# A change to a kernel

A Trainium2 kernel in Tile for eight cores. Each change is traced through the code before it is run; then its result is given, and at the end why.

## The reference

~~~python
import jax, jax.numpy as jnp
from jax import lax
import numpy as np
D_MODEL = 2048
BATCH = 1
SEQ = 512
DEPTH = 1
CHUNK = 64
N_PREV = 8
N_BAND = N_PREV + 1
MEM_LEN = 256
HEAD_DIM = 128
W_A = 512
CONV_WIDTH = 3
H_B = 8
W_B = H_B * HEAD_DIM
H_M = 4
W_M = H_M * HEAD_DIM
N_BRANCH = 3
MAX_REL = 256
EPS = 1e-6
SPLIT_SIZES = (W_A, W_A, W_A, W_A,
               W_B, W_B, W_B, W_B,
               W_M, W_M,
               D_MODEL, D_MODEL, D_MODEL)
N_IN = sum(SPLIT_SIZES)
kernel_name = "hybrid_gated_conv_chunkattn_memory"
def rms_norm(x, g):
    xf = x.astype(jnp.float32)
    y = xf * lax.rsqrt(jnp.mean(xf * xf, axis=-1, keepdims=True) + EPS)
    return (y * g.astype(jnp.float32)).astype(x.dtype)
def short_conv_mixer(b, c, xin, conv_w):
    u = c * xin
    s = u.shape[1]
    up = jnp.pad(u, ((0, 0), (CONV_WIDTH - 1, 0), (0, 0)))
    y = up[:, 0:s] * conv_w[0]
    for tap in range(1, CONV_WIDTH):
        y = y + up[:, tap:tap + s] * conv_w[tap]
    return b * y
def relative_bias(rel_table):
    j = jnp.arange(N_BAND, dtype=jnp.int32)[:, None, None]
    iq = jnp.arange(CHUNK, dtype=jnp.int32)[None, :, None]
    ik = jnp.arange(CHUNK, dtype=jnp.int32)[None, None, :]
    rel = (N_PREV - j) * CHUNK + iq - ik
    idx = jnp.clip(rel, -MAX_REL, MAX_REL) + MAX_REL
    bias = rel_table[idx]
    return jnp.transpose(bias, (3, 1, 0, 2))[:, None]
def chunk_band_attention(q, k, v, q_g, k_g, rel_table):
    bsz, s, h, dh = q.shape
    nc = s // CHUNK
    q = rms_norm(q, q_g) * (dh ** -0.5)
    k = rms_norm(k, k_g)
    qc = q.reshape(bsz, nc, CHUNK, h, dh)
    pad = ((0, 0), (N_PREV, 0), (0, 0), (0, 0), (0, 0))
    kp = jnp.pad(k.reshape(bsz, nc, CHUNK, h, dh), pad)
    vp = jnp.pad(v.reshape(bsz, nc, CHUNK, h, dh), pad)
    scores = jnp.stack([jnp.einsum('bnqhd,bnkhd->bhnqk', qc, kp[:, j:j + nc])
                        for j in range(N_BAND)], axis=4).astype(jnp.float32)
    scores = scores + relative_bias(rel_table).astype(jnp.float32)
    valid = (jnp.arange(nc)[:, None] - N_PREV + jnp.arange(N_BAND)[None, :]) >= 0
    scores = jnp.where(valid.reshape(1, 1, nc, 1, N_BAND, 1), scores, -1e30)
    p = jax.nn.softmax(scores.reshape(bsz, h, nc, CHUNK, N_BAND * CHUNK), axis=-1)
    p = p.reshape(bsz, h, nc, CHUNK, N_BAND, CHUNK).astype(v.dtype)
    out = jnp.einsum('bhnqk,bnkhd->bnqhd', p[:, :, :, :, 0], vp[:, 0:nc])
    for j in range(1, N_BAND):
        out = out + jnp.einsum('bhnqk,bnkhd->bnqhd', p[:, :, :, :, j], vp[:, j:j + nc])
    return out.reshape(bsz, s, h * dh)
def memory_attention(q, mk, mv, q_g, k_g):
    bsz, s, h, dh = q.shape
    q = rms_norm(q, q_g) * (dh ** -0.5)
    mk = rms_norm(mk, k_g)
    sc = jnp.einsum('bshd,bmhd->bhsm', q, mk).astype(jnp.float32)
    p = jax.nn.softmax(sc, axis=-1).astype(mv.dtype)
    return jnp.einsum('bhsm,bmhd->bshd', p, mv).reshape(bsz, s, h * dh)
def setup_float32(seed: int = 0) -> dict:
    key = jax.random.key(0)
    ks = jax.random.split(key, 20)
    f32 = jnp.float32
    nrm = lambda k, shape, scale: jax.random.normal(k, shape, f32) * scale
    return {
        "x": nrm(ks[0], (BATCH, SEQ, D_MODEL), 1.0),
        "mem": nrm(ks[1], (BATCH, MEM_LEN, D_MODEL), 1.0),
        "norm_g": 1.0 + nrm(ks[2], (DEPTH, D_MODEL), 0.02),
        "w_in": nrm(ks[3], (DEPTH, D_MODEL, N_IN), D_MODEL ** -0.5),
        "b_gate": nrm(ks[4], (DEPTH, N_BRANCH, D_MODEL), 0.02),
        "conv_w": nrm(ks[5], (DEPTH, CONV_WIDTH, W_A), CONV_WIDTH ** -0.5),
        "q_norm_g": 1.0 + nrm(ks[6], (DEPTH, HEAD_DIM), 0.02),
        "k_norm_g": 1.0 + nrm(ks[7], (DEPTH, HEAD_DIM), 0.02),
        "rel_table": nrm(ks[8], (DEPTH, 2 * MAX_REL + 1, H_B), 0.5),
        "mem_norm_g": 1.0 + nrm(ks[9], (DEPTH, D_MODEL), 0.02),
        "w_mem_kv": nrm(ks[10], (DEPTH, D_MODEL, 2 * W_M), D_MODEL ** -0.5),
        "mq_norm_g": 1.0 + nrm(ks[11], (DEPTH, HEAD_DIM), 0.02),
        "mk_norm_g": 1.0 + nrm(ks[12], (DEPTH, HEAD_DIM), 0.02),
        "w_branch_a": nrm(ks[13], (DEPTH, W_A, D_MODEL), W_A ** -0.5),
        "w_branch_b": nrm(ks[14], (DEPTH, W_B, D_MODEL), W_B ** -0.5),
        "w_branch_m": nrm(ks[15], (DEPTH, W_M, D_MODEL), W_M ** -0.5),
        "w_out": nrm(ks[16], (DEPTH, D_MODEL, D_MODEL), (2.0 * DEPTH * D_MODEL) ** -0.5),
    }
def reference_float32(x, mem, norm_g, w_in, b_gate, conv_w, q_norm_g, k_norm_g, rel_table,
              mem_norm_g, w_mem_kv, mq_norm_g, mk_norm_g, w_branch_a, w_branch_b,
              w_branch_m, w_out):
    bsz, s, _ = x.shape
    offsets = np.cumsum(SPLIT_SIZES)[:-1].tolist()
    for l in range(DEPTH):
        h = rms_norm(x, norm_g[l])
        proj = h @ w_in[l]
        (a_b, a_c, a_x, a_z, q, k, v, b_z, mq, m_z,
         g_a, g_b, g_m) = jnp.split(proj, offsets, axis=-1)
        ya = short_conv_mixer(a_b, a_c, a_x, conv_w[l]) * jax.nn.silu(a_z)
        ya = ya @ w_branch_a[l]
        yb = chunk_band_attention(q.reshape(bsz, s, H_B, HEAD_DIM),
                                  k.reshape(bsz, s, H_B, HEAD_DIM),
                                  v.reshape(bsz, s, H_B, HEAD_DIM),
                                  q_norm_g[l], k_norm_g[l], rel_table[l])
        yb = (yb * jax.nn.silu(b_z)) @ w_branch_b[l]
        mkv = rms_norm(mem, mem_norm_g[l]) @ w_mem_kv[l]
        mk, mv = jnp.split(mkv, 2, axis=-1)
        ym = memory_attention(mq.reshape(bsz, s, H_M, HEAD_DIM),
                              mk.reshape(bsz, MEM_LEN, H_M, HEAD_DIM),
                              mv.reshape(bsz, MEM_LEN, H_M, HEAD_DIM),
                              mq_norm_g[l], mk_norm_g[l])
        ym = (ym * jax.nn.silu(m_z)) @ w_branch_m[l]
        merged = (jax.nn.sigmoid(g_a + b_gate[l, 0]) * ya
                  + jax.nn.sigmoid(g_b + b_gate[l, 1]) * yb
                  + jax.nn.sigmoid(g_m + b_gate[l, 2]) * ym)
        x = x + merged @ w_out[l]
    return x
_drawn_inputs = setup_float32
def setup_float32(seed=0):
    import zlib
    import numpy as np
    out = dict(_drawn_inputs(seed))
    spreads = {}
    factors = {'norm_g': 5.846,
     'b_gate': 8.0,
     'q_norm_g': 64.0,
     'k_norm_g': 64.0,
     'rel_table': 35.968,
     'mem_norm_g': 64.0,
     'mq_norm_g': 64.0,
     'mk_norm_g': 64.0}
    for name, (base, spread) in spreads.items():
        noise = np.random.default_rng([zlib.crc32(name.encode()), seed]).standard_normal(out[name].shape)
        drawn = base * np.exp(spread * noise) if base else spread * noise
        out[name] = __import__('jax').numpy.asarray(drawn.astype(out[name].dtype))
    for name, factor in factors.items():
        out[name] = (out[name] * factor).astype(out[name].dtype)
    return out
def setup_inputs():
    return {k: jnp.asarray(v).astype(jnp.bfloat16) for k, v in setup_float32(0).items()}
def reference(**inputs):
    out = reference_float32(**{k: v.astype(jnp.float32) for k, v in inputs.items()})
    return jax.tree.map(lambda v: v.astype(jnp.bfloat16), out)
~~~

## The kernel

This version passes the check below.

~~~python
from contextlib import ExitStack
import numpy as np
import ml_dtypes
from concourse import mybir
import concourse.bass as bass
from concourse.libnrt import get_dma_mask_from_physical, PhysicalAddress
from concourse.replica_groups import logical_to_physical_core_id
BF = mybir.dt.bfloat16
F32 = mybir.dt.float32
ACT = mybir.ActivationFunctionType
OP = mybir.AluOpType
AX = mybir.AxisListType
NCORE = 8
D = 2048
S = 512
KC = 16
DH = 128
EPS = 1e-6
WARM = 26
def input_shard_spec():
    allc = ("core_a", "core_b", "hbm")
    return {
        "mem": (None, "hbm", None),
        "b_gate": (None, None, allc),
        "conv_w": (None, None, allc),
        "rel_table": (None, None, allc),
        "w_branch_a": (None, None, allc),
        "w_branch_b": (None, None, allc),
        "w_branch_m": (None, None, allc),
        "w_out": (None, None, allc),
    }
def rank0_of(arm):
    phys = logical_to_physical_core_id(arm.logical - arm.logical % NCORE, arm.node_id_4)
    return PhysicalAddress.from_phys(phys, node_id=arm.node_id_4), get_dma_mask_from_physical(arm.pa.phys, phys)
def kernel(tc, ins, outs):
    nc = tc.nc
    out = outs[0]
    groups = [list(range(NCORE))]
    ident_d = nc.inline_tensor(np.eye(128).astype(ml_dtypes.bfloat16), name="ident_bf")
    ident4_d = nc.inline_tensor(np.eye(128).astype(np.float32), name="ident_f32")
    with (
        ExitStack() as ctx,
        tc.sbuf_pool(name="cst", bufs=1) as cst,
        tc.sbuf_pool(name="wk", bufs=2) as wk,
        tc.psum_pool(name="ps", bufs=1) as ps,
        tc.tile_pool(name="dr", bufs=1, space=bass.MemoryType.DRAM) as dr,
    ):
        def T(shape, name, dt=BF, tag=None):
            return cst.tile(shape, dt, name=name, tag=tag or name)
        def W2(shape, name):
            return wk.tile(shape, F32, name=name, tag="t2k", bufs=5)
        PE, AC, DV, PL = mybir.EngineType.PE, mybir.EngineType.Activation, mybir.EngineType.DVE, mybir.EngineType.Pool
        ctx.enter_context(tc.manual_schedule(engines={PE, AC, DV, PL}))
        nhalf = cst.tile([128, 4], F32, name="nhalf")
        nc.vector.memset(nhalf[:], -0.5)
        def rsqrt(o, i):
            nc.gpsimd.tensor_tensor(out=o, in0=i, in1=nhalf[:, 0:o.shape[1]], op=OP.pow)
        def mm(shape=(128, 512), dt=F32):
            return ps.tile(list(shape), dt, name="mm", tag="mm", bufs=6)
        def tp():
            return ps.tile([128, 1024], BF, name="tp", tag="tp", bufs=2)
        ident = T([128, 128], "ident")
        ones = T([128, 128], "ones")
        identf = T([128, 128], "identf", F32)
        xs = T([128, 4, D], "xs")
        xraw = T([128, KC, S], "xraw")
        xT = T([128, KC, S], "xT")
        wg = [T([128, KC, 256], "wg%d" % j) for j in range(2)]
        wqkv = T([128, KC, 4, 128], "wqkv")
        wa = T([128, KC, 4, 64], "wa")
        wm = T([128, KC, 2, 128], "wm")
        wkv = T([128, KC, 2, 128], "wkv")
        mem = T([128, D], "mem")
        wba = T([128, 4, 256], "wba")
        wbb = T([128, 8, 256], "wbb")
        wbm = T([128, 4, 256], "wbm")
        xres = T([128, 4, 256], "xres")
        smx = T([32, 128], "smx")
        smr = T([16, 128], "smr")
        bias = T([128, S], "bias")
        gath_b = T([128, 8, S], "gath_b")
        gath_a = T([128, 8, S], "gath_a")
        gath_m = T([128, 8, 256], "gath_m")
        gath_kv = T([128, 8, 384], "gath_kv")
        sy = nc.sync
        w_in = ins["w_in"]
        def kview(ap):
            return ap.rearrange("(k p) c -> p k c", p=128)
        sy.dma_start(out=ident[:], in_=ident_d[:])
        for h in range(2):
            sy.dma_start(out=xs[:, 0, 1024 * h:1024 * h + 1024], in_=ins["x"][0, 0:128, 1024 * h:1024 * h + 1024])
        sy.dma_start(out=xs[:, 1, :], in_=ins["x"][0, 128:256, :])
        nc.scalar.dma_start(out=smx[0:16, :], in_=ins["norm_g"][0, :].rearrange("(k p) -> k p", p=128))
        nc.scalar.dma_start(out=smx[16:32, :], in_=ins["mem_norm_g"][0, :].rearrange("(k p) -> k p", p=128))
        rel = ins["rel_table"]
        relr = wk.tile([1, 513], BF, name="relr", tag="t2k", bufs=5)
        extr = wk.tile([1, 640], BF, name="extr", tag="t2k", bufs=5)
        nc.vector.memset(smr[:], 0.0)
        nc.vector.memset(ones[:], 1.0)
        nc.vector.memset(extr[:, 639:640], 0.0)
        nc.gpsimd.dma_start(out=relr[:], in_=rel[0, :, :].rearrange("r o -> o r"))
        for i, nm in enumerate(["q_norm_g", "k_norm_g", "mq_norm_g", "mk_norm_g"]):
            nc.gpsimd.dma_start(out=smr[i:i + 1, :], in_=ins[nm][:, :])
        nc.gpsimd.dma_start(out=smr[4:10, :], in_=ins["b_gate"][0, :, :].rearrange("j (b p) -> (j b) p", p=128))
        nc.gpsimd.dma_start(out=smr[10:13, 0:64], in_=ins["conv_w"][0, :, :])
        flip_d = nc.inline_tensor(np.eye(128)[::-1].copy().astype(ml_dtypes.bfloat16), name="flip_bf")
        flip = T([128, 128], "flip")
        pid = nc.partition_id(engines=[mybir.EngineType.SP, mybir.EngineType.Pool, DV, AC])
        pidv = pid
        half = pidv % 2
        def load_gate(j, eng=sy, step=8):
            for q in range(0, KC, step):
                eng.dma_start(out=wg[j][:, q:q + step, :],
                              in_=kview(w_in[0, 128 * q:128 * (q + step), bass.ds(pid * 256 + 7168 + 2048 * j, 256)]))
        load_gate(0, step=4)
        for t in range(2, 4):
            sy.dma_start(out=xs[:, t, :], in_=ins["x"][0, 128 * t:128 * t + 128, :])
        load_gate(1)
        def load_seg(dst, k0, k1, off):
            sy.dma_start(out=dst[:, k0:k1], in_=kview(w_in[0, 128 * k0:128 * k1, off]))
        for s_ in range(3):
            load_seg(wqkv[:, :, s_, :], 0, 16, bass.ds(pid * 128 + 2048 + 1024 * s_, 128))
        sy.dma_start(out=mem[:], in_=ins["mem"][0, :, :])
        for s_ in range(2):
            sy.dma_start(out=wkv[:, :, s_, :],
                         in_=kview(ins["w_mem_kv"][0, :, bass.ds((pid // 2) * 128 + 512 * s_, 128)]))
        smf = T([128, 48], "smf", F32)
        gxf, gmf = smf[:, 0:16], smf[:, 16:32]
        def transposes(src, dst, tsl, dve=1):
            for h in range(2):
                pt = mm((128, 1024), BF)
                for k in range(8):
                    nc.tensor.transpose(pt[:, 128 * k:128 * k + 128], src[:, 128 * (8 * h + k):128 * (8 * h + k) + 128], ident[:])
                o, i = dst[:, 8 * h:8 * h + 8, tsl], pt[:].rearrange("p (k t) -> p k t", k=8)
                if h != dve:
                    nc.scalar.copy(o, i)
                else:
                    nc.vector.tensor_copy(o, i)
        def xtr(t, h):
            pt = mm((128, 1024), BF)
            for k in range(8):
                nc.tensor.transpose(pt[:, 128 * k:128 * k + 128], xs[:, t, 128 * (8 * h + k):128 * (8 * h + k) + 128], ident[:])
            ks, ts = slice(8 * h, 8 * h + 8), slice(128 * t, 128 * t + 128)
            v = pt[:].rearrange("p (k t) -> p k t", k=8)
            nc.vector.tensor_tensor(out=xT[:, ks, ts], in0=v, in1=gxf[:, ks].unsqueeze(2).to_broadcast([128, 8, 128]), op=OP.mult)
            nc.scalar.copy(xraw[:, ks, ts], v)
        def gate_mm(pg, j, c0, c1, k0=0, k1=KC, o=0, first=True, last=True):
            for k in range(k0, k1):
                for b in range(2):
                    nc.tensor.matmul(pg[b][:, o:o + c1 - c0], lhsT=wg[j][:, k, 128 * b:128 * b + 128],
                                     rhs=xT[:, k, c0:c1], start=(first and k == 0), stop=(last and k == KC - 1))
        ssx = T([128, 4], "ssx", F32)
        def sq_x(t):
            nc.scalar.activation(xs[:, t, :], xs[:, t, :], ACT.Square, accum_out=ssx[:, t:t + 1])
        pw = tp()
        for _ in range(WARM):
            nc.tensor.matmul(pw[:, 0:256].bitcast(F32), lhsT=ones[:], rhs=ones[:], start=True, stop=True)
        pt = tp()
        nc.tensor.transpose(pt[:, 0:32], smx[:], ident[0:32, 0:32])
        nc.vector.tensor_copy(smf[:, 0:32], pt[:, 0:32])
        for t in range(2):
            for h in range(2):
                xtr(t, h)
        sq_x(0)
        pg0 = [mm(), mm()]
        def g0(t, q):
            gate_mm(pg0, 0, 128 * t, 128 * t + 128, 4 * q, 4 * q + 4, o=128 * t, first=(t == 0), last=(t == 3))
        for t, q in [(0, 0), (0, 1), (1, 0), (1, 1), (0, 2), (0, 3)]:
            g0(t, q)
        for h in range(2):
            xtr(2, h)
        sq_x(1)
        g0(1, 2)
        g0(1, 3)
        for h in range(2):
            xtr(3, h)
        sq_x(2)
        sq_x(3)
        for t in (2, 3):
            for q in range(4):
                g0(t, q)
        gmb = T([128, 8], "gmb")
        nc.vector.tensor_copy(gmb[:], gmf[:, 8:16])
        nc.vector.tensor_copy(extr[:, 255:639], bass.AP(relr.tensor, relr[:].offset + 512, [list(relr[:].ap[0]), [-1, 384]]))
        nc.vector.tensor_copy(extr[:, 0:255], relr[:, 512:513].to_broadcast([1, 255]))
        ext = dr.tile([1, 640], BF, name="ext")
        hank = T([128, S], "hank")
        e_ap = ext[:]
        nc.gpsimd.dma_start(out=ext[:], in_=extr[:])
        nc.gpsimd.dma_start(out=flip[:], in_=flip_d[:])
        nc.gpsimd.dma_start(out=identf[:], in_=ident4_d[:])
        sy.dma_start(out=hank[:], in_=bass.AP(e_ap.tensor, e_ap.offset, [[1, 128], [1, S]]))
        for s_ in range(2):
            sy.dma_start(out=wm[:, :, s_, :], in_=kview(w_in[0, :, bass.ds((pid // 2) * 128 + 6144 + 512 * s_, 128)]))
        for pos, s_ in enumerate([1, 2, 0, 3]):
            load_seg(wa[:, :, pos, :], 0, 16, bass.ds(pid * 64 + 512 * s_, 64))
        load_seg(wqkv[:, :, 3, :], 0, 16, bass.ds(pid * 128 + 5120, 128))
        wg.append(T([128, KC, 256], "wg2", tag="wg0"))
        sy.dma_start(out=wbb[:], in_=kview(ins["w_branch_b"][0, :, :]))
        msx = T([128, 4], "msx", F32)
        epsx = T([128, 4], "epsx", F32)
        rstd = T([128, 4], "rstd", F32)
        nc.vector.tensor_scalar(msx[:], ssx[:], 1.0 / D, EPS, op0=OP.mult, op1=OP.add)
        nc.vector.tensor_scalar(epsx[:], msx[:], EPS, None, op0=OP.mult)
        rsqrt(rstd[:], msx[:])
        epsh = T([128, 2], "epsh", F32)
        rbh = T([128, 256], "rbh", F32)
        nc.vector.tensor_copy(epsh[:], epsx[:, bass.ds(half * 2, 2)])
        xs2 = T([128, 2, KC, 256], "xs2", tag="xs")
        xh, xlo = xs2[:, 0], xs2[:, 1]
        nc.vector.tensor_copy(xh, xT[:, :, bass.ds(half * 256, 256)])
        def x_lo(k0, k1):
            for k in range(k0, k1):
                nc.vector.scalar_tensor_tensor(out=xlo[:, k, :], in0=xraw[:, k, bass.ds(half * 256, 256)], scalar=gxf[:, k:k + 1],
                                               in1=xh[:, k, :], op0=OP.mult, op1=OP.subtract)
        rhi = T([128, 4], "rhi")
        rhif = T([128, 4], "rhif", F32)
        rlo = T([128, 4], "rlo", F32)
        nc.vector.tensor_copy(rhi[:], rstd[:])
        nc.vector.tensor_copy(rhif[:], rhi[:])
        nc.vector.tensor_tensor(out=rlo[:], in0=rstd[:], in1=rhif[:], op=OP.subtract)
        dg = wk.tile([128, 2, S], BF, name="dg", tag="t2k", bufs=5)
        for t in range(4):
            nc.vector.tensor_scalar(dg[:, 0, 128 * t:128 * t + 128], ident[:], rhif[:, t:t + 1], None, op0=OP.mult)
            nc.vector.tensor_scalar(dg[:, 1, 128 * t:128 * t + 128], ident[:], rlo[:, t:t + 1], None, op0=OP.mult)
        x_lo(0, 16)
        tg = [[T([128, S], "tg%d_%d" % (j, b)) for b in range(2)] for j in range(3)]
        rbc = T([128, S], "rbc", F32)
        bgh = T([128, 6], "bgh", F32)
        def gate_act(j, pg, c0=0, c1=S):
            n = c1 - c0
            for b in range(2):
                gs = W2([128, S], "gs")
                nc.vector.tensor_tensor(out=gs[:, 0:n], in0=pg[b][:, 0:n], in1=rbc[:, c0:c1], op=OP.mult)
                nc.scalar.activation(tg[j][b][:, c0:c1], gs[:, 0:n], ACT.Tanh, bias=bgh[:, 2 * j + b:2 * j + b + 1], scale=0.5)
        pg1 = [mm(), mm()]
        gate_mm(pg1, 1, 0, S, 0, 12)
        pt = tp()
        nc.tensor.transpose(pt[:, 0:16], smr[:], ident[0:16, 0:16])
        nc.vector.tensor_copy(smf[:, 32:48], pt[:, 0:16])
        gqk = T([128, 2], "gqk", F32)
        nc.vector.scalar_tensor_tensor(out=gqk[:, 0:1], in0=smf[:, 32:33], scalar=DH ** -0.5, in1=smf[:, 33:34], op0=OP.mult, op1=OP.mult)
        nc.vector.scalar_tensor_tensor(out=gqk[:, 1:2], in0=smf[:, 34:35], scalar=DH ** -0.5, in1=smf[:, 35:36], op0=OP.mult, op1=OP.mult)
        nc.vector.tensor_scalar(bgh[:], smf[:, 36:42], 0.5, None, op0=OP.mult)
        convf = T([64, 3], "convf", F32)
        nc.vector.tensor_scalar(convf[:], smf[0:64, 42:45], 0.5, None, op0=OP.mult)
        pb = mm()
        nc.tensor.matmul(pb[:], lhsT=ones[:], rhs=dg[:, 0, :], start=True, stop=False)
        nc.tensor.matmul(pb[:], lhsT=ones[:], rhs=dg[:, 1, :], start=False, stop=True)
        nc.scalar.copy(rbc[:], pb[:])
        gate_act(0, pg0)
        gate_mm(pg1, 1, 0, S, 12, 16)
        gate_act(1, pg1)
        nc.vector.tensor_copy(rbh[:], rbc[:, bass.ds(half * 256, 256)])
        with tc.collective(
            replica_groups=groups,
            shared_outs=[gath_b[:], gath_a[:], gath_m[:], gath_kv[:]],
            sems=4,
        ) as cc:
            def gather(dst, src, pat, sem):
                inc = cc.remote_dma_broadcast_einops(dst, src, remote_sem=sem, repeat=pat)
                cc.wait_inc(sem, inc, acquire=[dst])
            qn = T([128, 4, DH], "qn")
            kn = T([128, 4, DH], "kn")
            vv = T([128, 4, DH], "vv")
            ss2 = T([128, 4, 2], "ss2", F32)
            rq = T([128, 4, 2], "rq", F32)
            def qkv(t):
                p = mm()
                for k in range(KC):
                    nc.tensor.matmul(p[:, 0:384], lhsT=xT[:, k, 128 * t:128 * t + 128], rhs=wqkv[:, k, 0:3, :],
                                     start=(k == 0), stop=(k == KC - 1))
                ssq, r = ss2[:, t, :], rq[:, t, :]
                for i in range(2):
                    sc = wk.tile([128, DH], F32, name="sc", tag="sc")
                    nc.scalar.activation(sc[:], p[:, 128 * i:128 * i + 128], ACT.Square, accum_out=ssq[:, i:i + 1])
                nc.scalar.activation(vv[:, t, :], p[:, 256:384], ACT.Copy, scale=rstd[:, t:t + 1])
                nc.vector.tensor_scalar(r, ssq, 1.0 / DH, epsx[:, t:t + 1], op0=OP.mult, op1=OP.add)
                rsqrt(r, r)
                return p
            def qk_norm(t, p):
                for i, dst in enumerate([qn[:, t, :], kn[:, t, :]]):
                    nc.vector.tensor_scalar(dst, p[:, 128 * i:128 * i + 128], rq[:, t, i:i + 1], None, op0=OP.mult)
            memT = T([128, KC, 128], "memT")
            memraw = T([128, KC, 128], "memraw")
            ssm = T([128, 1], "ssm", F32)
            msm = T([128, 1], "msm", F32)
            epsm = T([128, 1], "epsm", F32)
            rstdm = T([128, 1], "rstdm", F32)
            def mem_lo(eng, k0, k1):
                for k in range(k0, k1):
                    eng.scalar_tensor_tensor(out=memraw[:, k, :], in0=memraw[:, k, :], scalar=gmf[:, k:k + 1], in1=memT[:, k, :], op0=OP.mult, op1=OP.subtract)
            p = qkv(0)
            transposes(mem, memraw, slice(0, 128))
            nc.scalar.activation(mem[:], mem[:], ACT.Square, accum_out=ssm[:])
            qk_norm(0, p)
            nc.gpsimd.tensor_tensor(out=memT[:, 8:16, :], in0=memraw[:, 8:16, :], in1=gmb[:].unsqueeze(2).to_broadcast([128, 8, 128]), op=OP.mult)
            for k in range(8):
                nc.vector.tensor_scalar(memT[:, k, :], memraw[:, k, :], gmf[:, k:k + 1], None, op0=OP.mult)
            mem_lo(nc.vector, 0, 4)
            p = qkv(1)
            qk_norm(1, p)
            nc.vector.tensor_scalar(msm[:], ssm[:], 1.0 / D, EPS, op0=OP.mult, op1=OP.add)
            nc.vector.tensor_scalar(epsm[:], msm[:], EPS, None, op0=OP.mult)
            rsqrt(rstdm[:], msm[:])
            mem_lo(nc.vector, 4, 12)
            p = qkv(2)
            qk_norm(2, p)
            mem_lo(nc.vector, 12, 16)
            p = qkv(3)
            qk_norm(3, p)
            pk, pv = mm(), mm()
            for k in range(KC):
                nc.tensor.matmul(pk[:, 0:128], lhsT=memT[:, k, :], rhs=wkv[:, k, 0, :], start=(k == 0), stop=False)
            for k in range(KC):
                nc.tensor.matmul(pv[:, 0:128], lhsT=memT[:, k, :], rhs=wkv[:, k, 1, :], start=(k == 0), stop=(k == KC - 1))
            for k in range(KC):
                nc.tensor.matmul(pk[:, 0:128], lhsT=memraw[:, k, :], rhs=wkv[:, k, 0, :], start=False, stop=(k == KC - 1))
            kvsend = T([128, 384], "kvsend")
            mkn = T([128, 128], "mkn", F32)
            ssk = T([128, 1], "ssk", F32)
            rk = T([128, 1], "rk", F32)
            sc = wk.tile([128, DH], F32, name="sc", tag="sc")
            nc.scalar.activation(sc[:], pk[:, 0:128], ACT.Square, accum_out=ssk[:])
            nc.vector.tensor_scalar(rk[:], ssk[:], 1.0 / DH, epsm[:], op0=OP.mult, op1=OP.add)
            rsqrt(rk[:], rk[:])
            nc.scalar.activation(kvsend[:, 256:384], pv[:, 0:128], ACT.Copy, scale=rstdm[:])
            qT = T([128, S], "qT")
            kT = T([128, S], "kT")
            pt = tp()
            for t in range(4):
                nc.tensor.transpose(pt[:, 128 * t:128 * t + 128], qn[:, t, :], ident[:])
            for t in range(4):
                nc.tensor.transpose(pt[:, 512 + 128 * t:512 + 128 * t + 128], kn[:, t, :], ident[:])
            nc.vector.tensor_scalar(qT[:], pt[:, 0:512], gqk[:, 0:1], None, op0=OP.mult)
            nc.scalar.copy(kT[:], pt[:, 512:1024])
            nc.vector.tensor_scalar(mkn[:], pk[:, 0:128], rk[:], None, op0=OP.mult)
            pbias = mm()
            nc.tensor.matmul(pbias[:], lhsT=flip[:], rhs=hank[:], start=True, stop=True)
            nc.scalar.copy(bias[:], pbias[:])
            nc.vector.memset(bias[0:64, 448:512], -1e30)
            PT = T([128, 10, 128], "PT", tag="mem")
            rb2 = T([64, S], "rb2", F32, tag="memraw")
            nc.gpsimd.tensor_tensor(out=rb2[:], in0=rbc[0:64, :], in1=rbc[0:64, :], op=OP.mult)
            P = T([128, 4, S], "P", tag="wkv")
            sums = T([128, 8], "sums", F32)
            negm = T([128, 8], "negm", F32)
            rs = T([128, 8], "rs", F32)
            def softmax_a(n, psc, bias_ap, pdst, col):
                src = psc
                if bias_ap is not None:
                    sb = W2([128, S], "sb")
                    nc.vector.tensor_tensor(out=sb[:, 0:n], in0=psc, in1=bias_ap, op=OP.add)
                    src = sb[:, 0:n]
                nc.vector.reduce_max(negm[:, col:col + 1], src, axis=AX.X, negate=True)
                nc.scalar.activation(pdst, src, ACT.Exp, bias=negm[:, col:col + 1], accum_out=sums[:, col:col + 1])
            def softmax_b(pdst, col):
                nc.vector.reciprocal(rs[:, col:col + 1], sums[:, col:col + 1])
                nc.vector.tensor_scalar(pdst, pdst, rs[:, col:col + 1], None, op0=OP.mult)
            mqn = T([128, 2, DH], "mqn", F32)
            ssq2 = T([128, 2], "ssq2", F32)
            rq2 = T([128, 2], "rq2", F32)
            pqs = [mm(), mm()]
            def mq(t, lo):
                for k in range(KC):
                    nc.tensor.matmul(pqs[t][:, 0:128], lhsT=(xlo if lo else xh)[:, k, 128 * t:128 * t + 128], rhs=wm[:, k, 0, :],
                                     start=(k == 0 and not lo), stop=(k == KC - 1 and lo))
                if lo:
                    sc = wk.tile([128, DH], F32, name="sc", tag="sc")
                    nc.scalar.activation(sc[:], pqs[t][:, 0:128], ACT.Square, accum_out=ssq2[:, t:t + 1])
            mq(0, False)
            pt = mm()
            nc.tensor.transpose(pt[:, 0:128], mkn[:], identf[:])
            nc.vector.tensor_copy(kvsend[:, 0:128], pt[:, 0:128])
            nc.vector.tensor_tensor(out=kvsend[:, 128:256], in0=pt[:, 0:128], in1=kvsend[:, 0:128], op=OP.subtract)
            gather(gath_kv[:], kvsend[:], "R p f -> S p R f", cc.sems[0])
            def score(t):
                n = 128 * (t + 1)
                psc = mm()
                nc.tensor.matmul(psc[:, 0:n], lhsT=qT[:, 128 * t:128 * t + 128], rhs=kT[:, 0:n], start=True, stop=True)
                softmax_a(n, psc[:, 0:n], bias[:, 384 - 128 * t:512], P[:, t, 0:n], t)
            for t in range(3):
                score(t)
            psc3 = mm()
            nc.tensor.matmul(psc3[:], lhsT=qT[:, 384:512], rhs=kT[:], start=True, stop=True)
            mq(0, True)
            mq(1, False)
            mq(1, True)
            softmax_a(512, psc3[:], bias[:], P[:, 3, :], 3)
            load_gate(2, nc.scalar)
            nc.scalar.dma_start(out=wbm[:], in_=kview(ins["w_branch_m"][0, :, :]))
            nc.scalar.dma_start(out=wba[:], in_=kview(ins["w_branch_a"][0, :, :]))
            nc.scalar.dma_start(out=xres[:], in_=ins["x"][0, :, bass.ds(pid * 256, 256)].rearrange("(t p) c -> p t c", p=128))
            nc.vector.scalar_tensor_tensor(out=rq2[:], in0=ssq2[:], scalar=1.0 / DH, in1=epsh[:], op0=OP.mult, op1=OP.add)
            rsqrt(rq2[:], rq2[:])
            for t in range(2):
                softmax_b(P[:, t, 0:128 * (t + 1)], t)
            for t in range(2):
                nc.vector.tensor_scalar(mqn[:, t, :], pqs[t][:, 0:128], rq2[:, t:t + 1], None, op0=OP.mult)
            for t in range(2, 4):
                softmax_b(P[:, t, 0:128 * (t + 1)], t)
            def silu2(pz, rb, n, name):
                z = W2([128, S], "z")
                nc.vector.tensor_tensor(out=z[:, 0:n], in0=pz, in1=rb, op=OP.mult)
                th = W2([128, S], "th")
                nc.scalar.activation(th[:, 0:n], z[:, 0:n], ACT.Tanh, scale=0.5)
                o = T([128, n], name, F32)
                nc.vector.scalar_tensor_tensor(out=o[:], in0=th[:, 0:n], scalar=1.0, in1=z[:, 0:n], op0=OP.add, op1=OP.mult)
                return o
            pz = mm()
            for k in range(KC):
                nc.tensor.matmul(pz[:, 0:256], lhsT=wm[:, k, 1, :], rhs=xh[:, k, :], start=(k == 0), stop=(k == KC - 1))
            pzb = mm()
            def bz(k0, k1):
                for k in range(k0, k1):
                    nc.tensor.matmul(pzb[:], lhsT=wqkv[:, k, 3, :], rhs=xT[:, k, :], start=(k == 0), stop=(k == KC - 1))
            bz(0, 4)
            pt = mm()
            for t in range(2):
                nc.tensor.transpose(pt[:, 128 * t:128 * t + 128], mqn[:, t, :], identf[:])
            mqT = T([128, 2, 256], "mqT")
            nc.vector.tensor_scalar(mqT[:, 0, :], pt[:, 0:256], gqk[:, 1:2], None, op0=OP.mult)
            nc.vector.scalar_tensor_tensor(out=mqT[:, 1, :], in0=pt[:, 0:256], scalar=gqk[:, 1:2], in1=mqT[:, 0, :], op0=OP.mult, op1=OP.subtract)
            kv = T([128, 2, 3, 128], "kv")
            nc.vector.tensor_copy(kv[:], gath_kv[:, bass.ds((pidv // 2) * 2, 2), :].rearrange("p a (b c) -> p a b c", b=3))
            msil = silu2(pz[:, 0:256], rbh[:], 256, "msil")
            pta, ptb = tp(), tp()
            blk = lambda t, u: (t * (t + 1) // 2 + u)
            for t in range(4):
                for u in range(t + 1):
                    dst = pta[:, 128 * blk(t, u):128 * blk(t, u) + 128] if t < 3 else ptb[:, 128 * u:128 * u + 128]
                    nc.tensor.transpose(dst, P[:, t, 128 * u:128 * u + 128], ident[:])
            nc.scalar.copy(PT[:, 0:6, :], pta[:, 0:768].rearrange("p (u q) -> p u q", u=6))
            nc.scalar.copy(PT[:, 6:10, :], ptb[:, 0:512].rearrange("p (u q) -> p u q", u=4))
            bz(4, 8)
            PM = T([128, 2, 256], "PM")
            PMT = T([128, 2, 256], "PMT")
            for t in range(2):
                psc = mm()
                for i, (qi, ki) in enumerate([(0, 0), (1, 0), (0, 1)]):
                    nc.tensor.matmul(psc[:, 0:256], lhsT=mqT[:, qi, 128 * t:128 * t + 128], rhs=kv[:, :, ki, :], start=(i == 0), stop=(i == 2))
                softmax_a(256, psc[:, 0:256], None, PM[:, t, :], 4 + t)
            for t in range(2):
                softmax_b(PM[:, t, :], 4 + t)
            bz(8, 16)
            py = mm()
            for t in range(4):
                for u in range(t + 1):
                    nc.tensor.matmul(py[:, 128 * t:128 * t + 128], lhsT=vv[:, u, :], rhs=PT[:, blk(t, u), :],
                                     start=(u == 0), stop=(u == t))
            bsil = silu2(pzb[:], rbc[:], S, "bsil")
            pa0, pa1 = mm(), mm()
            def a_mm(i, pa, k0, k1):
                for k in range(k0, k1):
                    nc.tensor.matmul(pa[:], lhsT=wa[:, k, 2 * i:2 * i + 2, :], rhs=xT[:, k, :], start=(k == 0), stop=(k == KC - 1))
            pt = tp()
            for t in range(2):
                for u in range(2):
                    nc.tensor.transpose(pt[:, 256 * u + 128 * t:256 * u + 128 * t + 128], PM[:, t, 128 * u:128 * u + 128], ident[:])
            nc.scalar.copy(PMT[:], pt[:, 0:512].rearrange("p (u q) -> p u q", u=2))
            a_mm(0, pa0, 0, 6)
            pym = mm()
            for u in range(2):
                nc.tensor.matmul(pym[:, 0:256], lhsT=kv[:, u, 2, :], rhs=PMT[:, u, :], start=(u == 0), stop=(u == 1))
            zb = T([128, S], "zb")
            nc.vector.scalar_tensor_tensor(out=zb[:], in0=py[:], scalar=0.5, in1=bsil[:], op0=OP.mult, op1=OP.mult)
            gather(gath_b[:], zb[:], "R p f -> S p R f", cc.sems[1])
            zm = T([128, 256], "zm")
            nc.vector.scalar_tensor_tensor(out=zm[:], in0=pym[:, 0:256], scalar=0.5, in1=msil[:], op0=OP.mult, op1=OP.mult)
            gather(gath_m[:], zm[:], "R p f -> S p R f", cc.sems[2])
            a_mm(0, pa0, 6, 16)
            xe = W2([64, S], "xe")
            nc.scalar.copy(xe[:], pa0[64:128, :])
            u_ = T([64, S + 2], "u_", F32)
            nc.vector.memset(u_[:, 0:2], 0.0)
            cr = W2([64, S], "cr")
            nc.vector.tensor_tensor(out=cr[:], in0=pa0[0:64, :], in1=rb2[:], op=OP.mult)
            nc.vector.tensor_tensor(out=u_[:, 2:S + 2], in0=cr[:], in1=xe[:], op=OP.mult)
            cv = W2([64, S], "cv")
            nc.vector.tensor_scalar(cv[:], u_[:, 0:S], convf[:, 0:1], None, op0=OP.mult)
            for w in (1, 2):
                nc.vector.scalar_tensor_tensor(out=cv[:], in0=u_[:, w:S + w], scalar=convf[:, w:w + 1], in1=cv[:], op0=OP.mult, op1=OP.add)
            nc.vector.tensor_tensor(out=cv[:], in0=cv[:], in1=rbc[0:64, :], op=OP.mult)
            a_mm(1, pa1, 0, 16)
            zr = W2([64, S], "zr")
            tha = W2([64, S], "tha")
            nc.vector.tensor_tensor(out=zr[:], in0=pa1[64:128, :], in1=rbc[64:128, :], op=OP.mult)
            nc.scalar.activation(tha[:], zr[:], ACT.Tanh, scale=0.5)
            nc.vector.tensor_tensor(out=cv[:], in0=cv[:], in1=pa1[0:64, :], op=OP.mult)
            nc.vector.tensor_tensor(out=zr[:], in0=zr[:], in1=cv[:], op=OP.mult)
            za = T([64, S], "za")
            nc.vector.scalar_tensor_tensor(out=za[:], in0=tha[:], scalar=1.0, in1=zr[:], op0=OP.add, op1=OP.mult)
            gather(gath_a[0:64], za[:], "R p f -> S p R f", cc.sems[3])
            wo = T([128, KC, 256], "wo", tag="wa")
            sy.dma_start(out=wo[:], in_=kview(ins["w_out"][0, :, :]))
        gath_o = T([128, 4, 8, 256], "gath_o", tag="wqkv")
        mgx = T([128, 8192], "gath_mg", tag="xraw")
        gath_mg = [mgx[:, 0:4096].rearrange("p (r b f) -> p r b f", r=8, b=2),
                   mgx[:, 4096:6144].rearrange("p (r b f) -> p r b f", r=8, b=2),
                   mgx[:, 6144:8192].rearrange("p (r b f) -> p r b f", r=8, b=2)]
        with tc.collective(replica_groups=groups, shared_outs=[mgx[:], gath_o[:]], sems=7) as cc:
            SEG = [(0, 256, 0, 0), (256, 384, 1, 0), (384, 512, 1, 128)]
            def branch(i):
                c0, c1, h, m0 = SEG[i]
                n = c1 - c0
                mg = T([128, 2, n], "mgs%d" % i)
                pyb, pya, pym = [mm(), mm()], [mm(), mm()], [mm(), mm()]
                for b in range(2):
                    bs = slice(128 * b, 128 * b + 128)
                    for r in range(8):
                        nc.tensor.matmul(pyb[b][:, 0:n], lhsT=wbb[:, r, bs], rhs=gath_b[:, r, c0:c1], start=(r == 0), stop=(r == 7))
                    for r in range(4):
                        nc.tensor.matmul(pym[b][:, 0:n], lhsT=wbm[:, r, bs], rhs=gath_m[:, 2 * r + h, m0:m0 + n], start=(r == 0), stop=(r == 3))
                m1 = [wk.tile([128, 256], F32, name="m1", tag="m1") for _ in range(2)]
                m2 = [wk.tile([128, 256], F32, name="m2", tag="m2") for _ in range(2)]
                for b in range(2):
                    nc.vector.scalar_tensor_tensor(out=m1[b][:, 0:n], in0=tg[1][b][:, c0:c1], scalar=1.0, in1=pyb[b][:, 0:n], op0=OP.add, op1=OP.mult)
                    nc.vector.scalar_tensor_tensor(out=m2[b][:, 0:n], in0=tg[2][b][:, c0:c1], scalar=1.0, in1=pym[b][:, 0:n], op0=OP.add, op1=OP.mult)
                    nc.vector.tensor_tensor(out=m1[b][:, 0:n], in0=m1[b][:, 0:n], in1=m2[b][:, 0:n], op=OP.add)
                    if i == 0 and b == 0:
                        nc.vector.tensor_copy(gath_a[64:128, 0:8:2, :], gath_a[0:64, 1:8:2, :])
                for b in range(2):
                    bs = slice(128 * b, 128 * b + 128)
                    for r in range(4):
                        nc.tensor.matmul(pya[b][:, 0:n], lhsT=wba[:, r, bs], rhs=gath_a[:, 2 * r, c0:c1], start=(r == 0), stop=(r == 3))
                    m3 = wk.tile([128, 256], F32, name="m3", tag="m3")
                    nc.vector.scalar_tensor_tensor(out=m3[:, 0:n], in0=tg[0][b][:, c0:c1], scalar=1.0, in1=pya[b][:, 0:n], op0=OP.add, op1=OP.mult)
                    nc.vector.tensor_tensor(out=mg[:, b, :], in0=m1[b][:, 0:n], in1=m3[:, 0:n], op=OP.add)
                inc = cc.remote_dma_broadcast_einops(gath_mg[i], mg[:], remote_sem=cc.sems[i], repeat="R p b f -> S p R b f")
                cc.wait_inc(cc.sems[i], inc, acquire=[gath_mg[i]])
            def w_out(t):
                i, c0 = [(0, 0), (0, 128), (1, 0), (2, 0)][t]
                po = mm()
                for r in range(8):
                    for b in range(2):
                        nc.tensor.matmul(po[:, 0:256], lhsT=gath_mg[i][:, r, b, c0:c0 + 128], rhs=wo[:, 2 * r + b, :],
                                         start=(r == 0 and b == 0), stop=(r == 7 and b == 1))
                ob = wk.tile([128, 256], BF, name="ob", tag="ob", bufs=4)
                nc.vector.scalar_tensor_tensor(out=ob[:], in0=po[:, 0:256], scalar=0.5, in1=xres[:, t, :], op0=OP.mult, op1=OP.add)
                for arm in tc.SwitchCoreId([mybir.EngineType.Pool], n=128):
                    pa, mask = rank0_of(arm)
                    cc.remote_dma(gath_o[:, t, arm.logical % NCORE, :], ob[:], remote_sem=cc.sems[3 + t],
                                  pid=pa.pnc, routing_id=pa.rid, dma_engine_mask=mask)
            pg2 = [mm(), mm()]
            gate_mm(pg2, 2, 0, 256)
            gate_act(2, pg2, 0, 256)
            branch(0)
            pg2 = [mm(), mm()]
            gate_mm(pg2, 2, 256, 512)
            gate_act(2, pg2, 256, 512)
            branch(1)
            w_out(0)
            branch(2)
            for t in range(1, 4):
                w_out(t)
            with tc.If(pid == 0):
                for t in range(4):
                    cc.wait_inc(cc.sems[3 + t], 4 * 16 + 4 * 8, acquire=[gath_o[:, t]])
                    sy.dma_start(out=out[0, 128 * t:128 * t + 128, :], in_=gath_o[:, t].rearrange("p r f -> p (r f)"))
~~~

## The check

Each version is built for the chip and then run in the instruction-level simulator with its race detector on. The run must end, and the outputs must be finite and agree with the reference within bounds. A version can fail by a data race, a semaphore race, a deadlock, NaN or inf, wrong values, a read of memory that it has not written, or a refusal by the build. The simulator fills memory that was never written with NaN and refuses most reads of bytes that still belong to an earlier tile. Tile gives a tile its slot at its first write; tiles of one tag take their slots in the order in which the code first writes them, while other ready work may be reordered; a deadlock over slots is found when the kernel is built.

## Change 1, to the kernel above

~~~diff
--- before.py
+++ after.py
@@ -143,38 +143,44 @@
             ks, ts = slice(8 * h, 8 * h + 8), slice(128 * t, 128 * t + 128)
             v = pt[:].rearrange("p (k t) -> p k t", k=8)
             nc.vector.tensor_tensor(out=xT[:, ks, ts], in0=v, in1=gxf[:, ks].unsqueeze(2).to_broadcast([128, 8, 128]), op=OP.mult)
-            nc.scalar.copy(xraw[:, ks, ts], v)
+            return lambda: nc.scalar.copy(xraw[:, ks, ts], v)
         def gate_mm(pg, j, c0, c1, k0=0, k1=KC, o=0, first=True, last=True):
             for k in range(k0, k1):
                 for b in range(2):
                     nc.tensor.matmul(pg[b][:, o:o + c1 - c0], lhsT=wg[j][:, k, 128 * b:128 * b + 128],
                                      rhs=xT[:, k, c0:c1], start=(first and k == 0), stop=(last and k == KC - 1))
         ssx = T([128, 4], "ssx", F32)
+        sqj = T([128, D], "sqj", tag="memraw")
         def sq_x(t):
-            nc.scalar.activation(xs[:, t, :], xs[:, t, :], ACT.Square, accum_out=ssx[:, t:t + 1])
+            nc.scalar.activation(sqj[:], xs[:, t, :], ACT.Square, accum_out=ssx[:, t:t + 1])
         pw = tp()
         for _ in range(WARM):
             nc.tensor.matmul(pw[:, 0:256].bitcast(F32), lhsT=ones[:], rhs=ones[:], start=True, stop=True)
         pt = tp()
         nc.tensor.transpose(pt[:, 0:32], smx[:], ident[0:32, 0:32])
         nc.vector.tensor_copy(smf[:, 0:32], pt[:, 0:32])
-        for t in range(2):
-            for h in range(2):
-                xtr(t, h)
         sq_x(0)
+        raw0 = [xtr(0, h) for h in range(2)]
+        for f in raw0:
+            f()
+        sq_x(1)
+        raw1 = [xtr(1, h) for h in range(2)]
+        for f in raw1:
+            f()
         pg0 = [mm(), mm()]
         def g0(t, q):
             gate_mm(pg0, 0, 128 * t, 128 * t + 128, 4 * q, 4 * q + 4, o=128 * t, first=(t == 0), last=(t == 3))
         for t, q in [(0, 0), (0, 1), (1, 0), (1, 1), (0, 2), (0, 3)]:
             g0(t, q)
-        for h in range(2):
-            xtr(2, h)
-        sq_x(1)
+        raw2 = [xtr(2, h) for h in range(2)]
+        for f in raw2:
+            f()
+        sq_x(2)
         g0(1, 2)
         g0(1, 3)
-        for h in range(2):
-            xtr(3, h)
-        sq_x(2)
+        raw3 = [xtr(3, h) for h in range(2)]
+        for f in raw3:
+            f()
         sq_x(3)
         for t in (2, 3):
             for q in range(4):
@@ -197,6 +203,16 @@
         load_seg(wqkv[:, :, 3, :], 0, 16, bass.ds(pid * 128 + 5120, 128))
         wg.append(T([128, KC, 256], "wg2", tag="wg0"))
         sy.dma_start(out=wbb[:], in_=kview(ins["w_branch_b"][0, :, :]))
+        pt = tp()
+        nc.tensor.transpose(pt[:, 0:16], smr[:], ident[0:16, 0:16])
+        nc.vector.tensor_copy(smf[:, 32:48], pt[:, 0:16])
+        gqk = T([128, 2], "gqk", F32)
+        nc.vector.scalar_tensor_tensor(out=gqk[:, 0:1], in0=smf[:, 32:33], scalar=DH ** -0.5, in1=smf[:, 33:34], op0=OP.mult, op1=OP.mult)
+        nc.vector.scalar_tensor_tensor(out=gqk[:, 1:2], in0=smf[:, 34:35], scalar=DH ** -0.5, in1=smf[:, 35:36], op0=OP.mult, op1=OP.mult)
+        bgh = T([128, 6], "bgh", F32)
+        nc.vector.tensor_scalar(bgh[:], smf[:, 36:42], 0.5, None, op0=OP.mult)
+        convf = T([64, 3], "convf", F32)
+        nc.vector.tensor_scalar(convf[:], smf[0:64, 42:45], 0.5, None, op0=OP.mult)
         msx = T([128, 4], "msx", F32)
         epsx = T([128, 4], "epsx", F32)
         rstd = T([128, 4], "rstd", F32)
@@ -226,7 +242,6 @@
         x_lo(0, 16)
         tg = [[T([128, S], "tg%d_%d" % (j, b)) for b in range(2)] for j in range(3)]
         rbc = T([128, S], "rbc", F32)
-        bgh = T([128, 6], "bgh", F32)
         def gate_act(j, pg, c0=0, c1=S):
             n = c1 - c0
             for b in range(2):
@@ -235,15 +250,6 @@
                 nc.scalar.activation(tg[j][b][:, c0:c1], gs[:, 0:n], ACT.Tanh, bias=bgh[:, 2 * j + b:2 * j + b + 1], scale=0.5)
         pg1 = [mm(), mm()]
         gate_mm(pg1, 1, 0, S, 0, 12)
-        pt = tp()
-        nc.tensor.transpose(pt[:, 0:16], smr[:], ident[0:16, 0:16])
-        nc.vector.tensor_copy(smf[:, 32:48], pt[:, 0:16])
-        gqk = T([128, 2], "gqk", F32)
-        nc.vector.scalar_tensor_tensor(out=gqk[:, 0:1], in0=smf[:, 32:33], scalar=DH ** -0.5, in1=smf[:, 33:34], op0=OP.mult, op1=OP.mult)
-        nc.vector.scalar_tensor_tensor(out=gqk[:, 1:2], in0=smf[:, 34:35], scalar=DH ** -0.5, in1=smf[:, 35:36], op0=OP.mult, op1=OP.mult)
-        nc.vector.tensor_scalar(bgh[:], smf[:, 36:42], 0.5, None, op0=OP.mult)
-        convf = T([64, 3], "convf", F32)
-        nc.vector.tensor_scalar(convf[:], smf[0:64, 42:45], 0.5, None, op0=OP.mult)
         pb = mm()
         nc.tensor.matmul(pb[:], lhsT=ones[:], rhs=dg[:, 0, :], start=True, stop=False)
         nc.tensor.matmul(pb[:], lhsT=ones[:], rhs=dg[:, 1, :], start=False, stop=True)
~~~

### Trace

1. The hunks in order.
   - `xtr` no longer issues `nc.scalar.copy(xraw[:, ks, ts], v)`. It returns a lambda that does so. Touches the `mm` PSUM tiles and `xraw`.
   - New tile `sqj`, [128, 2048] bf16, tag `memraw`. `sq_x` writes its squares there instead of over `xs[:, t, :]`. `ssx` columns are unchanged.
   - The prologue is reordered: `sq_x(0)`, `xtr(0,·)`, copies, `sq_x(1)`, `xtr(1,·)`, copies, `pg0` with its first six `g0`, `xtr(2,·)`, copies, `sq_x(2)`, two `g0`, `xtr(3,·)`, copies, `sq_x(3)`.
   - The `smr` transpose with `gqk`, `bgh` and `convf` moves from the middle of `gate_mm(pg1, ...)` to just before `msx`. Touches tag `tp`, `smf[:, 32:48]` and three small tiles.
   - The old `bgh` line and the old block are deleted.

2. The lambda. Could a late-bound variable make every copy use the last `t, h`? `ks`, `ts`, `v` are locals of one `xtr` call, so each call has its own cell. `raw0[0]` copies k 0..7, t 0; `raw0[1]` copies k 8..15, t 0. Each returned list is run: `raw0`, `raw1`, `raw2`, `raw3`, two calls each. That makes eight copies covering 16 k by 512 columns of `xraw`, the same eight as before. No other caller of `xtr` is printed; `transposes` is a separate function. Each source tile is still held by `v`, and the copy counts as an accessor of it, so its slot stays taken until the copy is done.

3. PSUM slots, tag `mm`, six of them. Tiles in order: t0h0 → 0, t0h1 → 1, t1 → 2, 3, `pg0` → 4, 5, t2 → 0, 1, t3 → 2, 3, then `pg1` → 0, 1, `pb` → 2.
   - Can the delay of the copies close a cycle? t2h0 needs slot 0, freed by the copy of t0h0. That copy sits on ScalarE behind `sq_x(0)`, which waits for the `xs` row-0 DMAs.
   - t3 needs slots 2, 3, freed by `raw1`, behind `sq_x(1)`, which waits for the `xs` row-1 DMA.
   - `pg1` needs `raw2` and `pb` needs `raw3`; ahead of them on ScalarE come earlier copies and squares. None of these waits on a later PE instruction. Two transpose tiles are live before their copies, against six slots, so there is no cycle.

4. Bank conflicts. VectorE reads bank t0h0 for `xT`, then t0h1; ScalarE copies t0h0, then t0h1. The Trainium skill's PSUM page says that even two engines' reads of one bank and quadrant collide. Could the VectorE multiply and the ScalarE copy now overlap in one bank? Both are accesses to the same tile, and same-bank pairs of two engines within a tensor are serialised in traced order: multiply, then copy. While ScalarE copies t0h0, VectorE may be in t0h1, a different bank. Closed by the tile-level dependence.

5. `sq_x(0)` before the transposes. Formerly the square overwrote `xs[:, t, :]`, so it had to follow the PE reads. Now `nc.scalar.activation(sqj[:], xs[:, t, :], ...)` only reads `xs`, and PE reading the same rows beside it is harmless.
   - Who fills the rows? Row 0 comes from two half-row DMAs, row 1 from one, rows 2 and 3 from the `range(2, 4)` loop, all traced before `sq_x`.
   - Who read the squared values out of `xs`? Nobody: the next user of the slot is `xs2`, tag `xs`, written after every transpose and square on `xs`. `xh` and `xlo` take data from `xT` and `xraw`.
   - The sums in `ssx` are the same fp32 accumulations over the same elements.

6. `sqj` in tag `memraw`, one slot. Sizes: `sqj` 2048 × 2 = 4096 bytes per partition, `memraw` 16 × 128 × 2 = 4096, `rb2` 512 × 4 = 2048. The slot maximum stays 4096, so nothing grows.
   - First writes in code order: `sqj` at `sq_x(0)`, `memraw` in `transposes(mem, memraw, ...)`, `rb2` on Pool. `sqj`'s last accessor is `sq_x(3)`, well before `qkv(0)`; nobody touches `sqj` afterwards.
   - `memraw` is first written by the ScalarE copy for h 0 and the VectorE copy for h 1. Must VectorE wait for ScalarE? It takes the release of `sqj`, which depends only on `sq_x(3)`. That same square must already finish before `msx` reads `ssx`, earlier on VectorE. No cycle and no stale read, since `memraw` is wholly written by the two halves before `memT` and `mem_lo` read it.
   - Four successive squares overwrite `sqj` on one engine. Write-after-write dependencies are tracked; the content is never read. A write-only tile is not new here: `sc` in `qkv` and `pw` are also never read.
   - Operands: SBUF bf16 in, SBUF bf16 out, fp32 `accum_out` of [128, 1]. Legal for ScalarE.

7. The moved `smr` block. Writers of `smr`: `memset(smr[:], 0.0)`, four gain rows, rows 4..9 from `b_gate`, rows 10..12 from `conv_w`, all traced far above. The transpose reads all 16 rows, which are complete or zero. Output `pt[:, 0:16]` is bf16 from bf16, with a 16 × 16 identity.
   - `tp` order: `pw`, `smx`'s `pt`, `smr`'s `pt`, still third. It takes `pw`'s slot, released after the warm matmuls.
   - Names: `gqk`, `bgh`, `convf` are assigned before `gate_act` is called. `bgh` is created once, and the old `bgh = T(...)` line is removed, so no second tile splits writer from reader.
   - Columns: `smf` 36..41 are rows 4..9, and 42..44 are rows 10..12, as before. `dg` and `x_lo` do not touch these columns.

8. Could the earlier VectorE wait deadlock? VectorE now stops at `tensor_copy(smf[:, 32:48], pt[:, 0:16])` for the PE transpose, behind all sixteen `g0` calls on PE. Those need `xT` from earlier VectorE work, `wg0`, and `xs` rows by SP DMAs.
   - The transpose also needs the Pool DMAs into `smr`, issued before the `ext` DMA. `ext` itself needs `extr`, and the `extr` copies precede the moved block on VectorE.
   - `rsqrt(rstd...)` on Pool comes after `msx`, later than the block. PE's next work, `gate_mm(pg1, ...)`, needs no later VectorE result. `pb` needs `dg`, whose chain starts after the block and does not wait on `pg1`. No loop.

9. The deleted place. `gate_mm(pg1, 1, 0, S, 0, 12)` is now followed directly by `pb`. `pg1` holds slots 0, 1 with its group open, and `pb` is in slot 2, another bank, so `start=True` in `pb` clears nothing of `pg1`. `gate_mm(pg1, 1, 0, S, 12, 16)` continues with start false. `gate_act(0, pg0)` reads `bgh` after its VectorE write.

10. Weighing. No fault was met. The riskiest new access is the square into `sqj`, which borrows `memraw`'s slot. It closes on `sq_x(3)` being its last accessor, before the first write of `memraw`. The deferred copies close on the six-slot count and on the serialised multiply-then-copy order. The values computed are the same as before, so the forecast is that this version passes.

Verdict before the run: it passes the check (chance of passing: 95 in 100).

### Result

The version passed the check.

## Why change 1 passed

A near version gave wrong values:

~~~text
AssertionError: relative error 6.298889e+00 > 2e-2
assert 6.298889184535102 < 0.02
~~~

From that version to this one:

~~~diff
--- before.py
+++ after.py
@@ -151,6 +151,7 @@
                                      rhs=xT[:, k, c0:c1], start=(first and k == 0), stop=(last and k == KC - 1))
         ssx = T([128, 4], "ssx", F32)
+        sqj = T([128, D], "sqj", tag="memraw")
         def sq_x(t):
-            nc.scalar.activation(xs[:, t, :], xs[:, t, :], ACT.Square, accum_out=ssx[:, t:t + 1])
+            nc.scalar.activation(sqj[:], xs[:, t, :], ACT.Square, accum_out=ssx[:, t:t + 1])
         pw = tp()
         for _ in range(WARM):
~~~

The change puts `sq_x(0)` ahead of `xtr(0, h)`, and `sq_x(1)` ahead of `xtr(1, h)`. The version holds because `sq_x` no longer writes its source: `nc.scalar.activation(sqj[:], xs[:, t, :], ACT.Square, accum_out=ssx[:, t:t + 1])` only reads `xs`, so the later `nc.tensor.transpose(..., xs[:, t, ...], ident[:])` still finds x.

In the kernel before the change the square overwrote `xs[:, t, :]`, and the traced order protected it: each `sq_x(t)` stood after the `xtr(t, h)` calls of its row.

The near version differs only in the two `sqj` lines. Its in-place square therefore ran before the transposes of rows 0 and 1, and they moved x squared into `xT` and `xraw`. `rstd` stayed right, since `accum_out` sums the squares of the original x. Gates, q, k, v, the conv branch and the memory queries were built on wrong data for tokens 0 to 255. The run ended with `relative error 6.298889e+00 > 2e-2`; the message names no line, but only the two `sqj` lines separate that version from the one that passed.

The deciding rule is from the language: Tile keeps the order in which the code traces write and read, so a misplaced in-place write gives finite wrong numbers and no race.

The borrowed slot is safe because `sq_x(3)` is the last accessor of `sqj`, before `transposes(mem, memraw, slice(0, 128))`.

The trace in hindsight. The forecast was right. Step 5 decided it: it noted that the in-place square "had to follow the PE reads" and that now the square only reads `xs`, and the near version, which kept the in-place square in the new order, gave wrong values. Step 6 closed the other real risk, the `memraw` slot, with `sq_x(3)` as `sqj`'s last accessor. The six-slot walk in step 3 and the sixteen `g0` calls in step 8 recount correctly. The pass settles the slot-cycle doubts of steps 3, 6 and 8 for this build. Bank conflicts (step 4) on a chip: not run. No step rested on left-out lines or a guess.

To carry over. When an instruction that overwrites its own input is moved ahead of another reader of that input, check that its output goes to a separate tile, since tracked dependencies keep the new order and give wrong values without any race; then check that the borrowed tile's last access precedes the slot's next owner.
